# A change to a kernel

A Trainium2 kernel in raw Bass. Each change is traced through the code before it is run; then its result is given, and at the end why.

## The inputs

From the reference program:

~~~python
D_MODEL = 1024
BATCH = 1
SEQ = 256
DEPTH = 2
DEC_BATCH = 8
DEC_SEQ = 4
PAST_LEN = 2048
PAGE_SIZE = 128
MIX_A = D_MODEL // 2
SSM_GROUP = 16
NG_A = MIX_A // SSM_GROUP
SSM_STATE = 64
MIX_B = D_MODEL - MIX_A
HD_B = 64
NH_B = MIX_B // HD_B
CHUNK = 128
MIX_WIDTH = MIX_A + MIX_B
IN_WIDTH = MIX_A + 2 * MIX_B
D_FF = ((8 * D_MODEL // 3 + 63) // 64) * 64
N_EXPERTS = 8
TOP_K = 2
D_FF_EXPERT = D_FF // 2
N_DENSE = (DEPTH + 1) // 2
N_MOE = DEPTH // 2
EPS = 1e-6
DT_MIN = 1e-3
DT_MAX = 1e-1
kernel_name = "hybrid_s5_gmlp_decoder_step"
~~~

The reference program's inputs, by name, type and shape:

~~~text
x_prompt: float32 [1, 256, 1024]
x_sample: float32 [8, 4, 1024]
state_ssm_re: float32 [2, 8, 32, 64]
state_ssm_im: float32 [2, 8, 32, 64]
norm_mix: float32 [2, 1024]
w_in: float32 [2, 1024, 1536]
ssm_a_re: float32 [2, 32, 64]
ssm_a_im: float32 [2, 32, 64]
ssm_log_dt: float32 [2, 32]
ssm_b_re: float32 [2, 32, 64, 16]
ssm_b_im: float32 [2, 32, 64, 16]
ssm_c_re: float32 [2, 32, 16, 64]
ssm_c_im: float32 [2, 32, 16, 64]
ssm_d: float32 [2, 32, 16]
glu_w: float32 [2, 32, 16, 32]
glu_b: float32 [2, 32, 32]
sgu_w: float32 [2, 8, 128, 128]
sgu_b: float32 [2, 8, 128]
sgu_ln_g: float32 [2, 8, 64]
sgu_ln_b: float32 [2, 8, 64]
out_norm_a: float32 [2, 512]
out_norm_b: float32 [2, 512]
w_out: float32 [2, 1024, 1024]
norm_ffn: float32 [2, 1024]
ffn_w_gate: float32 [1, 1024, 2752]
ffn_w_up: float32 [1, 1024, 2752]
ffn_w_down: float32 [1, 2752, 1024]
router_w: float32 [1, 1024, 8]
router_b: float32 [1, 8]
moe_w_gate: float32 [1, 8, 1024, 1376]
moe_w_up: float32 [1, 8, 1024, 1376]
moe_w_down: float32 [1, 8, 1376, 1024]
norm_final: float32 [1024]
~~~

## The kernel

This version passes the check below. Parts that the changes do not touch are left out, as marked.

~~~python
from contextlib import ExitStack
import numpy as np
import concourse.bass as bass
from concourse import mybir
F32 = mybir.dt.float32
F32R = mybir.dt.float32r
I32 = mybir.dt.int32
U32 = mybir.dt.uint32
ALU = mybir.AluOpType
ACT = mybir.ActivationFunctionType
AX = mybir.AxisListType
P = 128
DEPTH = 2
DM = 1024
KT = DM // P
BS, LS = 8, 4
NSAMP = BS * LS
NPROMPT = 256
T = NSAMP + NPROMPT
# ... lines 20 to 23 left out
TILES = [(0, NSAMP), (NSAMP, P), (NSAMP + P, P)]
MIX = DM // 2
MT = MIX // P
IN_W = 3 * MIX
NG, GH, NST = 32, 16, 64
NP = NG // 2
# ... lines 30 to 32 left out
FT = 11
NE = 8
# ... lines 35 to 37 left out
MAXPASS = 3
# ... lines 39 to 51 left out
NCOL = _at
X_OUT = [0, 24]
# ... lines 54 to 63 left out
SLOT = 2 * FF
LEAD = KT
# ... lines 66 to 78 left out
def moe_by_pool(n):
    return n in POOL_LEAD if n < LEAD else (n - LEAD) % PER in POOL_STEPS
# ... lines 81 to 83 left out
def step_of(n, last=None):
# ... lines 85 to 89 left out
def bc(ap, n):
    return ap.unsqueeze(2).to_broadcast([ap.shape[0], ap.shape[1], n])
def rows(kk):
    return P if kk < FT - 1 else FF - P * (FT - 1)
def build(nc, x_d, consts_d, cols_d, misc_d, w_in_d, w_out_d, b_d, c_d, glu_d, ln_d, wst_d, wss_d,
# ... lines 95 to 97 left out
    with ctx:
        def sb(name, n, dt=F32):
            return ctx.enter_context(nc.sbuf_tensor(name, [P, n], dt))
        def sem(name):
            return ctx.enter_context(nc.semaphore(name))
# ... lines 103 to 108 left out
        G = sb("G", KT * IN_W)
# ... lines 110 to 114 left out
        _, wraw_d = over(("gap_raw", 8512, F32), ("wraw_d", SLOT, F32))
        hgb, _, wrnd_d = over(("hgb", 2 * KT * P, F32R), ("gap_rnd", 8512 - 2 * KT * P, F32), ("wrnd_d", SLOT, F32R))
        D = sb("D", FT * DM)
        Md, = over(("Md", 2 * FT * T + KT * T, F32R))
        Me, = over(("Me", 10016, F32R))
        M = sb("M", 11584)
# ... lines 121 to 124 left out
        cols = sb("cols", DEPTH * NCOL + 8)
# ... lines 126 to 132 left out
        eps = sb("eps", 1)
        ni_sb = sb("ni_sb", 1, I32)
        x = xb[:, :].rearrange("p (k t) -> p k t", t=T)
        h = hb[:, :].rearrange("p (k t) -> p k t", t=T)
        ident = consts[:, 0:P]
        upper = consts[:, P:2 * P]
        strict = consts[:, 2 * P:3 * P]
        iota = consts[:, 3 * P:4 * P]
        ones = consts[:, 4 * P:5 * P]
        rw = misc[:, 0:64].rearrange("p (k e) -> p k e", e=NE)
        rb = misc[:, 64:72]
        sbr = M[0:1, 10272:11328].rearrange("p (h t) -> p h t", h=NH)
        wssv = M[0:NSAMP, 11328:11584].rearrange("p (h t) -> p h t", h=NH)
        def col(l, name, i=0, n=1):
            return cols[:, l * NCOL + COLS[name][0] + i:l * NCOL + COLS[name][0] + i + n]
        w_in = G[:, :].rearrange("p (k f) -> p k f", f=IN_W)
        w_out = D[:, 0:KT * DM].rearrange("p (k f) -> p k f", f=DM)
# ... lines 150 to 175 left out
        Kt = M[:, 0:2048].rearrange("p (q s f) -> p q s f", q=MT, s=CH)
        rot = M[:, 2048:4096].rearrange("p (r n c) -> p r n c", r=2, n=NP)
        S = M[:, 4096:6432].rearrange("p (r n c) -> p r n c", r=2, n=NP)
        ua = M[:, 6432:7584].rearrange("p (q t) -> p q t", q=MT)
        ub = M[:, 7584:8736].rearrange("p (q t) -> p q t", q=MT)
        v = M[:, 8736:10272].rearrange("p (t f) -> p t f", t=3)
        sq2 = M[:, 0:KT * T].rearrange("p (k t) -> p k t", t=T)
        hid_h = Md[:, 0:FT * T].rearrange("p (m t) -> p m t", t=T)
# ... lines 184 to 189 stand in the diff
        het_l = Me[:, 7552:8960].rearrange("p (k s) -> p k s", k=FT)
        ye_h, ye_l = Me[:, 6144:7168], Me[:, 7552:8576]
        oh = Me[:, 8960:9728].rearrange("p (t s) -> p t s", t=3)
        sgt = Me[:, 9728:10016]
        he = M[:, 10016:11392]
        gslot = M[:, 11392:11393]
# ... lines 196 to 213 left out
        def dense_chunk(n):
# ... lines 215 to 220 left out
            return "down", kk, 0, rows(kk), DM
        def extent(step):
            return (rows(step[1]), DM) if step[0] == "down" else (P, FF)
        small = G[:, 11008:11168]
        lg = small[:, 0:24].rearrange("p (t e) -> p t e", t=3)
        m8 = small[:, 24:48].rearrange("p (t e) -> p t e", t=3)
        ixf = small[:, 48:72].rearrange("p (t e) -> p t e", t=3)
        mask = small[:, 72:96].rearrange("p (t e) -> p t e", t=3)
        gts = small[:, 96:120].rearrange("p (t e) -> p t e", t=3)
        e1 = small[:, 120:123]
        w0 = small[:, 123:126]
# ... lines 232 to 237 stand in the diff
        pos = postab[:, :].rearrange("p (t i) -> p t i", t=3)
        gat = gatetab[:, :].rearrange("p (t i) -> p t i", t=3)
# ... lines 240 to 245 stand in the diff
        mix_in = sem("mix_in")
        w_in_in = [sem(f"w_in_in{j}") for j in range(PIECES)]
        w_out_in = [sem(f"w_out_in{j}") for j in range(PIECES)]
        raw_in = [sem(f"raw_in{j}") for j in range(NRAW)]
        out_done = sem("out_done")
# ... lines 251 to 261 left out
        sq_ready = sem("sq_ready")
        ms_mm = sem("ms_mm")
        sd_ready = sem("sd_ready")
        h_ready = sem("h_ready")
        xadd = sem("xadd")
# ... lines 267 to 301 left out
        hh_ready = sem("hh_ready")
        hl_ready = sem("hl_ready")
        gu_mm = sem("gu_mm")
        silu_ready = sem("silu_ready")
        hid_ready = sem("hid_ready")
# ... lines 307 to 313 stand in the diff
        d_ready = sem("d_ready")
        e_ready = sem("e_ready")
        mask_ready = sem("mask_ready")
        pos_mm = sem("pos_mm")
        ni_ready = sem("ni_ready")
# ... lines 319 to 337 left out
        dve_chain = sem("dve_chain")
# ... lines 339 to 355 left out
        def _(sp):
            sp.dma_start(x, x_d).then_inc(x_in, 16)
            sp.dma_start(consts[:, :], consts_d).then_inc(const_in, 16)
            sp.dma_start(cols[:, :], cols_d).then_inc(const_in, 16)
            sp.dma_start(misc[:, :], misc_d).then_inc(const_in, 16)
            def load_in(l):
                src = w_in_d[l].rearrange("(k p) f -> p k f", p=P)
                for j, (k0, k1, f) in enumerate([(0, 4, 0), (4, KT, 0), (0, KT, 2 * MIX), (0, KT, MIX)]):
                    sp.dma_start(w_in[:, k0:k1, f:f + MIX], src[:, k0:k1, f:f + MIX]).then_inc(w_in_in[j], 16)
            def load_out(l):
                src = w_out_d[l].rearrange("(k p) f -> p k f", p=P)
                for j in range(PIECES):
                    sp.dma_start(w_out[:, 2 * j:2 * j + 2, :], src[:, 2 * j:2 * j + 2, :]).then_inc(w_out_in[j], 16)
            def raw_free(n):
                wait_low(sp, n - NRAW)
            load_in(0)
            for l in range(DEPTH):
                sp.wait_ge(bt_mm, 8 * (l + 1))
                sp.wait_ge(k_mm, l + 1)
                sp.wait_ge(cp_ready, l + 1)
                sp.wait_ge(rot_ready, l + 1)
                sp.wait_ge(st_ready, 4 * (l + 1))
                load_out(l)
                sp.wait_ge(ub_mm, 4 * (l + 1))
                if l == 0:
                    for n in range(DENSE):
# ... lines 382 to 385 left out
                        if kind == "down":
                            src = ffn_d_d[0, f0 + a * P:f0 + a * P + r, :]
                            dst = raw_slot(n)[0:r, 0:w]
                        else:
                            f0 += 2 * P * a
                            src = (ffn_g_d if kind == "gate" else ffn_u_d)[0].rearrange("(k p) f -> p k f", p=P)
                            if a < MPAIRS:
                                src = src[:, 4 * kh:4 * kh + 4, f0:f0 + 2 * P]
                                dst = raw_slot(n)[:, 0:w].rearrange("p (k f) -> p k f", k=4)
                            else:
                                src = src[:, :, f0:f0 + rows(FT - 1)]
                                dst = raw_slot(n)[:, 0:w].rearrange("p (k f) -> p k f", k=KT)
                        sp.dma_start(dst, src).then_inc(raw_in[n % NRAW], 16)
                    sp.wait_ge(chunk_used, DENSE)
                    load_in(1)
            def load_expert_chunk(e, row, step, n, i=None):
                kind, k = step
                r, w = extent(step)
                src = down_rows[bass.ds(row + k * P, r), :] if kind == "down" else (
                    moe_g_d if kind == "gate" else moe_u_d)[e, k * P:k * P + r, :]
                if n >= NSLOT:
                    sp.wait_ge(w_used, upto(i, 2 * PER, n - NSLOT + 1))
                sp.dma_start(raw_half(n)[0:r, 0:w], src).then_inc(w_in_slot[n % NSLOT], 16)
            for n in range(4):
                load_expert_chunk(0, 0, step_of(n), n)
            sp.wait_ge(y_mm, 4 * DEPTH)
            for n in range(4, 8):
                load_expert_chunk(0, 0, step_of(n), n)
            sp.wait_ge(glu_mm, 4 * DEPTH)
            load_expert_chunk(0, 0, step_of(8), 8)
            sp.wait_ge(ni_ready, 1)
            more = sp.value_load(ni_sb[0:1, 0:1], min_val=NE // 2 - 1, max_val=MAXPASS * NE // 2 - 1)
            def load_pair(i, last):
                experts = [(i * 2 + e) % NE for e in range(2 if last else 3)]
                rows_at = [sp.snap(experts[e] * FF) for e in range(2)]
                for n in range(NSLOT, NSLOT + 2 * PER - (PER - len(LAST_STEPS) + 1 if last else 0)):
                    step = step_of(n, LEAD + PER if last else None)
                    e = (n - LEAD) // PER + (step[0] == "gate")
                    load_expert_chunk(experts[e], rows_at[e % 2], step, n, i)
            with sp.Fori(0, more) as i:
# ... lines 426 to 432 stand in the diff
        def _(pool):
            n_chain = [0]
            def link(ins):
                n_chain[0] += 1
                ins.then_inc(pool_chain, 1)
                pool.wait_ge(pool_chain, n_chain[0])
            def low(n):
# ... lines 440 to 442 left out
                pool.tensor_tensor(lo[0:r, 0:w], raw_slot(n)[0:r, 0:w], hi[0:r, 0:w].bitcast(F32),
                                   ALU.subtract).then_inc(lo_pool, 1)
            def moe_low(n, i=None, last=None):
                r, w = extent(step_of(n, last))
                hi, lo = halves(n)
                pool.wait_ge(w_hi, upto(i, 2 * PER, n + 1))
                pool.tensor_tensor(lo[0:r, 0:w], raw_half(n)[0:r, 0:w], hi[0:r, 0:w].bitcast(F32),
                                   ALU.subtract).then_inc(w_lo_pool, 1)
            for l in range(DEPTH):
# ... lines 452 to 459 left out
                pool.dma_start(M[0:NSAMP, 11328:11584], wss_d[l]).then_inc(mix_in, 16)
                pool.dma_start(M[0:1, 10272:11328], sbias_d[l:l + 1, :]).then_inc(mix_in, 16)
                for r in range(2):
                    pool.dma_start(S[:, r, :, 0:NCS], h0_d[l, :, r]).then_inc(mix_in, 16)
                pool.memset(M[:, 0:2048], 0.0).then_inc(set_ready, 1)
# ... lines 465 to 514 left out
                pool.dma_start(vn_d[l], v[0:NSAMP, 0, :]).then_inc(vn_out, 16)
# ... lines 516 to 521 left out
            pool.wait_ge(fin_out, 32 * DEPTH)
            pool.wait_ge(vn_out, 16 * DEPTH)
# ... lines 524 to 526 left out
            pool.wait_ge(ni_ready, 1)
# ... lines 528 to 536 left out
        def _(act):
            def squares(src, dst, k0, wait):
                for k in range(src.shape[1]):
                    wait(k)
                    act.activation(dst[:, k0 + k, :], src[:, k, :], ACT.Square).then_inc(sq_ready, 1)
            def root(n, b, width, slot):
                act.wait_ge(ms_mm, n + 1)
                act.activation(rs[:, slot * T:(slot + 1) * T], bank(b), ACT.Sqrt, bias=eps[:, 0:1],
                               scale=1.0 / width).then_inc(sd_ready, 1)
            def high(n):
# ... lines 547 to 550 left out
                act.activation(split_slot(n)[0][0:r, 0:w], raw_slot(n)[0:r, 0:w], ACT.Copy).then_inc(hi_done, 1)
            def moe_high(n, i=None, last=None):
                r, w = extent(step_of(n, last))
                act.wait_ge(w_in_slot[n % NSLOT], upto(i, 16 * (2 * PER // NSLOT), 16 * (n // NSLOT + 1)))
                act.activation(halves(n)[0][0:r, 0:w], raw_half(n)[0:r, 0:w], ACT.Copy).then_inc(w_hi, 1)
            def hidden_act(hf, p):
# ... lines 557 to 562 left out
                act.activation(buf, ps[0:r, 4 * (p % 2):4 * (p % 2) + nb, 0:T], ACT.Silu).then_inc(silu_ready, 1)
                act.wait_ge(hid_ready, n + 1)
                act.activation(hid_h[0:r, 2 * p:2 * p + nb, :], buf, ACT.Copy).then_inc(hidh_ready, 1)
            act.wait_ge(dve_chain, 1)
            for l in range(DEPTH):
# ... lines 568 to 570 left out
                else:
                    squares(x, h, 0, lambda k: act.wait_ge(xadd, X_DENSE[1] + k + 1))
# ... lines 573 to 576 left out
                act.activation(sv(0), col(l, "log_dt", 0, 16), ACT.Exp).then_inc(dt_ready, 1)
                act.wait_ge(th_ready, l + 1)
                act.activation(sv(3), sv(1), ACT.Exp)
                act.activation(sv(4), sv(1), ACT.Exp, scale=float(CH)).then_inc(mag_ready, 1)
# ... lines 581 to 583 left out
                for q in range(MT):
                    act.wait_ge(ua_mm, 4 * l + q + 1)
                    act.activation(ua[:, q, :], bank(q), ACT.Copy).then_inc(ua_ready, 1)
# ... lines 587 to 596 left out
                for t, (_, n) in enumerate(TILES):
                    act.wait_ge(v_mm, 3 * l + t + 1)
                    act.activation(v[0:n, t, :], ps[0:n, t, :], ACT.Gelu_apprx_tanh).then_inc(v_ready, 1)
                for n in range(2 * MT):
                    r, q = divmod(n, MT)
                    act.wait_ge(bt_mm, 8 * l + n + 1)
                    act.activation(BT[:, r, 4 * q:4 * q + 4, :],
                                   ps[:, n % 4, :].rearrange("p (n s) -> p n s", n=4),
                                   ACT.Copy).then_inc(bt_ready, 1)
# ... lines 606 to 611 left out
                for q in range(MT):
                    act.wait_ge(ub_mm, 4 * l + q + 1)
                    act.activation(ub[:, q, :], bank(q), ACT.Gelu_apprx_tanh).then_inc(ub_ready, 1)
                for q in range(MT):
                    act.wait_ge(y_mm, 4 * l + q + 1)
                    act.activation(ua[:, q, :], bank((q + 1) % 4), ACT.Gelu_apprx_tanh).then_inc(y_ready, 1)
                for q in range(MT):
# ... lines 619 to 621 left out
                    act.activation(sg[:, (q % 2) * T:(q % 2 + 1) * T], bank(2 if q % 2 == 0 else 0),
                                   ACT.Tanh, bias=hb2[:, 4 * l + q:4 * l + q + 1],
                                   scale=0.5).then_inc(th2_ready, 1)
                squares(ub, h, MT, lambda k: act.wait_ge(yb_ready, 4 * l + k + 1))
                squares(ua, h, 0, lambda k: act.wait_ge(ya_ready, 4 * l + k + 1))
                root(4 * l + 1, 4, MIX, 1)
                root(4 * l + 2, 5, MIX, 0)
                if l == 0:
                    high(0)
# ... lines 631 to 639 stand in the diff
                    act.wait_ge(wo_mm, 8)
                    for n in range(5, DENSE + NSPLIT):
                        if n >= NSPLIT:
                            hf, c = divmod(n - NSPLIT, HALF_CHUNKS)
                            if c < 4 * MPAIRS and c % 4 == 3:
                                hidden_act(hf, c // 4)
                            elif c == 4 * MPAIRS + 1:
# ... lines 647 to 660 stand in the diff
                return ps[:, (4, 3, 5, 4)[r], :].rearrange("p (k s) -> p k s", s=2 * P)
            for r in range(4):
                act.wait_ge(gather_mm, r + 1)
                both = ps[:, 3 + r, :].rearrange("p (k s) -> p k s", s=2 * P)
                act.activation(hg_h[0][:, 2 * r:2 * r + 2, :], both[:, :, 0:P], ACT.Copy)
                act.activation(hg_h[1][:, 2 * r:2 * r + 2, :], both[:, :, P:2 * P], ACT.Copy).then_inc(hgh_ready, 1)
            for n in range(LEAD, LEAD + ACT_AHEAD):
                moe_high(n)
            act.wait_ge(ni_ready, 1)
            more = act.value_load(ni_sb[0:1, 0:1], min_val=NE // 2 - 1, max_val=MAXPASS * NE // 2 - 1)
            def one(i, a, last, final):
                n0, steps, end = expert(a, last)
                d0 = steps.index(("down", 0))
                ends = LEAD + PER if final else None
                for q in range(len(steps)):
                    if q == 0:
                        act.wait_ge(w_used, upto(i, 2 * PER, n0))
                        for b, (f0, f1) in enumerate(FCH):
                            act.activation(he[:, f0:f1], ps[:, b, 0:f1 - f0], ACT.Silu).then_inc(esilu_ready, 1)
                    if q == KT and a == 1 and not last:
                        act.wait_ge(w_used, upto(i, 2 * PER, n0 + KT))
                        act.activation(hg_h[1], stage, ACT.Copy).then_inc(hgbh_ready, 1)
# ... lines 683 to 692 left out
                    if a == 0 and not final and q - d0 in (5, 6, 9, 10):
                        r = (5, 6, 9, 10).index(q - d0)
                        act.wait_ge(gather_mm, i * 4 + 4 + r + 1)
                        act.activation(stage[:, 2 * r:2 * r + 2, :], gathered(r)[:, :, P:2 * P], ACT.Copy)
                        act.activation(hg_h[0][:, 2 * r:2 * r + 2, :], gathered(r)[:, :, 0:P], ACT.Copy).then_inc(hgh_ready, 1)
                    if q == d0 + FT:
                        output_act(i, a, n0 + q)
                    if (n := n0 + q + ACT_AHEAD) < (ends + len(LAST_STEPS) if final else n + 1):
                        moe_high(n, i, ends)
                if last:
                    output_act(i, a, n0 + len(steps))
            def output_act(i, a, used):
                act.wait_ge(w_used, upto(i, 2 * PER, used))
                act.wait_ge(sgt_ready, each(i, a, 1, 1))
                for b in range(2):
                    act.activation(ye_h[:, 512 * b:512 * b + 512], ps[:, 6 + b, :], ACT.Copy,
                                   scale=gslot).then_inc(yeh_ready, 1)
            with act.Fori(0, more) as i:
                for a in range(2):
                    one(i, a, False, False)
            for a in range(2):
# ... lines 714 to 720 stand in the diff
                for k in range(n):
                    pe.wait_ge(sq_ready, need + k + 1)
                    mm = pe.matmul(bank(b), ones, src[:, k0 + k, :], start=(k == 0), stop=(k == n - 1))
                mm.then_inc(ms_mm, 1)
            def split_mm(out, w_hi, w_lo, x_hi, x_lo, start, stop):
# ... lines 726 to 729 left out
            for l in range(DEPTH):
                mean_sum(h, 0, KT, 0, 24 * l)
                for q in range(MT):
                    for k in range(KT):
                        if q == 0:
                            pe.wait_ge(h_ready, 24 * l + k + 1)
                            pe.wait_ge(w_in_in[k // 4], 16 * (l + 1))
                        mm = pe.matmul(bank(q), w_in[:, k, q * P:(q + 1) * P], h[:, k, :],
# ... lines 738 to 788 left out
                for ft in range(MT):
                    for hh in range(2):
# ... lines 791 to 800 left out
                        for t in range(1, 3):
                            t0 = TILES[t][0]
# ... lines 803 to 806 left out
                for q in range(MT):
# ... lines 808 to 812 left out
                    for s in range(CH):
                        pe.matmul(yv[:, :, s:CH], Kt[:, q, s, :], uv[:, :, 0:CH - s],
                                  start=(s == 0), stop=False, skip_group_check=True)
                    for r in range(2):
                        for j in range(CH):
                            for pp in range(4):
                                n = 4 * q + pp
                                mm = pe.matmul(yv[32 * pp:32 * pp + 32, :, j], CPX[:, r, n, j + 1, :],
                                               S[:, r, n, 0:NCH], start=False,
                                               stop=(r == 1), skip_group_check=True)
                    mm.then_inc(y_mm, 1)
                for q in range(MT):
                    pe.wait_ge(y_ready, 4 * (l + 1))
                    if q >= 2:
                        pe.wait_ge(ya_ready, 4 * l + q - 1)
                    for z in range(2):
                        b = [1, 2][z] if q % 2 == 0 else [3, 0][z]
                        mm = pe.matmul(bank(b), glu[:, q, z, :], ua[:, q, :], start=True, stop=True)
                    mm.then_inc(glu_mm, 1)
# ... lines 832 to 849 stand in the diff
                            if p >= 2:
                                pe.wait_ge(hid_ready, (MPAIRS + 1) * hf + p - 1)
                            elif hf:
                                pe.wait_ge(xadd, X_DENSE[0] + 4 * (p + 1))
                            nb, r, nk = (2, P, 4) if p < MPAIRS else (1, rows(FT - 1), KT)
                            for z in range(2):
                                for k0 in range(0, KT, nk):
# ... lines 857 to 859 left out
                                    for m in range(nb):
                                        for k in range(nk):
                                            if n == 0 and m == 0 or n == 1 and m == 0:
                                                pe.wait_ge(hl_ready, k0 + k + 1)
                                            f = slice(m * P, m * P + r)
                                            mm = split_mm(ps[0:r, 4 * (p % 2) + 2 * z + m, 0:T],
# ... lines 866 to 870 left out
                        for kk in range(FT):
# ... lines 872 to 875 left out
                            for m in range(KT):
                                if kk == 0 and m % 4 == 0:
                                    pe.wait_ge(hid_ready, (MPAIRS + 1) * hf + MPAIRS + m // 4)
                                f = slice(m * P, (m + 1) * P)
                                mm = split_mm(bank(m), w_hi[0:r, f], w_lo[0:r, f], hid_h[0:r, kk, :],
                                              hid_l[0:r, kk, :], kk == 0, kk == FT - 1)
                                if kk == FT - 1 and m < KT - 1:
# ... lines 883 to 900 stand in the diff
                    lhs = strict[0:w, 0:n] if u == t else ones[0:w, 0:n]
                    pe.matmul(ps[0:n, 7, 8 * t:8 * t + 8], lhs, mask[0:w, u, :], start=(u == 0), stop=(u == t))
            for u, (_, w) in enumerate(TILES):
                mm = pe.matmul(ps[:, 7, 24:32], ones[0:w, :], mask[0:w, u, :], start=(u == 0), stop=(u == 2))
            mm.then_inc(pos_mm, 1)
            pe.wait_ge(tokl_ready, 6)
            def gather(r, b):
                for k in (2 * r, 2 * r + 1):
                    for t in (1, 2, 0):
                        n = TILES[t][1]
                        for z, part in enumerate((tok_h, tok_l)):
                            mm = pe.matmul(bank(b, 2 * P, (k % 2) * 2 * P), part[0:n, t, k * P:(k + 1) * P],
                                           oh[0:n, t, :], start=(t == 1 and z == 0), stop=(t == 0 and z == 1))
                mm.then_inc(gather_mm, 1)
            def gate_or_up(n, i, hg, k, b0):
                wait_halves(pe, n, i)
                w_hi, w_lo = halves(n)
                for b, (f0, f1) in enumerate(FCH):
                    o = ps[:, b0 + b, 0:f1 - f0]
# ... lines 920 to 927 left out
            def scatter(k, i, a, gathers):
# ... lines 929 to 935 left out
                elif k >= 5:
                    pe.wait_ge(xadd, each(i, a, 8, X_MOE + k - 1))
# ... lines 938 to 940 left out
                pe.matmul(bank(b), ye_l[:, f], sgt, start=False, stop=True).then_inc(sc_mm, 1)
# ... lines 942 to 948 left out
            pe.wait_ge(ni_ready, 1)
            more = pe.value_load(ni_sb[0:1, 0:1], min_val=NE // 2 - 1, max_val=MAXPASS * NE // 2 - 1)
            def one(i, a, last, final):
                n0, steps, _ = expert(a, last)
                gathers = a == 0 and not final
                for q, (kind, k) in enumerate(steps):
                    if q == 0:
                        pe.wait_ge(xadd, each(i, a, 8, X_MOE - 8 + 3))
# ... lines 957 to 974 left out
                    if kind == "down":
                        if k == 0:
                            pe.wait_ge(xadd, each(i, a, 8, X_MOE))
# ... lines 978 to 991 left out
                        if k == 1:
                            pe.wait_ge(goh_ready, each(i, a, 1, 1))
                            for t in (1, 2, 0):
                                t0, n = TILES[t]
# ... lines 996 to 1019 left out
        def _(dve):
            n_chain = [0]
            def link(ins):
                n_chain[0] += 1
                ins.then_inc(dve_chain, 1)
                dve.wait_ge(dve_chain, n_chain[0])
            def tt(o, a, b, op):
                return dve.tensor_tensor(o, a, b, op)
            def normalise(n, slot, pairs):
                dve.wait_ge(sd_ready, n)
                r = rs[:, slot * T:(slot + 1) * T]
                link(dve.reciprocal(r, r))
                for dst, src, gain in pairs:
                    dve.scalar_tensor_tensor(dst, src, gain, r, ALU.mult, ALU.mult).then_inc(h_ready, 1)
            def add_to_x(k, b):
                tt(x[:, k, :], x[:, k, :], bank(b), ALU.add).then_inc(xadd, 1)
            def low(n):
# ... lines 1037 to 1039 left out
                tt(lo[0:r, 0:w], raw_slot(n)[0:r, 0:w], hi[0:r, 0:w].bitcast(F32), ALU.subtract).then_inc(lo_dve, 1)
            def moe_low(n, i=None, last=None):
                r, w = extent(step_of(n, last))
                hi, lo = halves(n)
                dve.wait_ge(w_hi, upto(i, 2 * PER, n + 1))
                tt(lo[0:r, 0:w], raw_half(n)[0:r, 0:w], hi[0:r, 0:w].bitcast(F32), ALU.subtract).then_inc(w_lo_dve, 1)
            def hidden_dve(hf, p):
# ... lines 1047 to 1051 left out
                tt(buf, buf, ps[0:r, b0:b0 + nb, 0:T], ALU.mult).then_inc(hid_ready, 1)
                dve.wait_ge(hidh_ready, n + 1)
                tt(hid_l[0:r, 2 * p:2 * p + nb, :], buf, hid_h[0:r, 2 * p:2 * p + nb, :].bitcast(F32),
                   ALU.subtract).then_inc(hidl_ready, 1)
# ... lines 1056 to 1059 left out
            for l in range(DEPTH):
# ... lines 1061 to 1073 left out
                dve.tensor_scalar(sv(6), sv(6), TWO_PI / 4, None, ALU.add).then_inc(ang_ready, 1)
# ... lines 1075 to 1144 left out
                for t, (_, n) in enumerate(TILES):
# ... lines 1146 to 1148 left out
                    tt(v[0:n, t, :], v[0:n, t, :], lnb[0:n, :], ALU.add).then_inc(vn_ready, 1)
# ... lines 1150 to 1167 left out
                for q in range(MT):
# ... lines 1169 to 1191 left out
                    tt(oi, oi, v4(tmp), ALU.add).then_inc(st_ready, 1)
# ... lines 1193 to 1206 left out
                for ft in range(MT):
                    dve.wait_ge(sgu_mm, 4 * l + ft + 1)
                    dve.wait_ge(ub_ready, 4 * l + ft + 1)
                    tt(ub[:, ft, :], ub[:, ft, :], bank(4 + ft), ALU.mult).then_inc(yb_ready, 1)
                for q in range(MT):
                    dve.wait_ge(th2_ready, 4 * l + q + 1)
                    s_ = sg[:, (q % 2) * T:(q % 2 + 1) * T]
                    link(dve.tensor_scalar(s_, s_, 0.5, 0.5, ALU.mult, ALU.add))
                    dve.scalar_tensor_tensor(ua[:, q, :], bank(1 if q % 2 == 0 else 3), col(l, "glu_b1", q), s_,
                                             ALU.add, ALU.mult).then_inc(ya_ready, 1)
                dve.wait_ge(ya_ready, 4 * (l + 1))
                dve.wait_ge(yb_ready, 4 * (l + 1))
                for slot, n in ((1, 2), (0, 3)):
                    dve.wait_ge(sd_ready, 4 * l + n)
                    last = dve.reciprocal(rs[:, slot * T:(slot + 1) * T], rs[:, slot * T:(slot + 1) * T])
                link(last)
                for k in range(KT):
                    src, gain = (ua, "out_norm_a") if k < MT else (ub, "out_norm_b")
                    slot = 0 if k < MT else 1
                    dve.scalar_tensor_tensor(h[:, k, :], src[:, k % MT, :], col(l, gain, k % MT),
                                             rs[:, slot * T:(slot + 1) * T],
                                             ALU.mult, ALU.mult).then_inc(h_ready, 1)
# ... lines 1229 to 1239 stand in the diff
                        tt(h_l[:, k, :], h[:, k, :], h_h[:, k, :].bitcast(F32), ALU.subtract).then_inc(hl_ready, 1)
                    for n in range(5, DENSE + NSPLIT):
                        if n >= NSPLIT:
                            hf, c = divmod(n - NSPLIT, HALF_CHUNKS)
                            if c < 4 * MPAIRS and c % 4 == 3:
# ... lines 1245 to 1247 left out
                            elif c == HALF_CHUNKS - 1:
                                for m in range(KT):
                                    if m < KT - 1:
                                        dve.wait_ge(dn_mm, (KT - 1) * hf + m + 1)
                                    else:
                                        dve.wait_ge(chunk_used, HALF_CHUNKS * (hf + 1))
                                    dve.wait_ge(xadd, X_DENSE[0] + 8 * hf)
                                    add_to_x(m, m)
# ... lines 1256 to 1321 stand in the diff
                        last = dve.tensor_scalar(oh[0:n, t, a * P:(a + 1) * P], iota[0:n, :],
                                                 pos[0:n, t, bass.ds(i + a, 1)], None, ALU.is_equal)
                last.then_inc(oh_ready, 1)
            def gated_one_hots(i):
                for t, (_, n) in enumerate(TILES):
                    last = dve.tensor_scalar(goh[0:n, t, :], iota[0:n, :], pos[0:n, t, bass.ds(i, 1)],
                                             gat[0:n, t, bass.ds(i, 1)], ALU.is_equal, ALU.mult)
                last.then_inc(goh_ready, 1)
            def output_dve(i, a):
                for b in range(2):
                    f = slice(512 * b, 512 * b + 512)
                    dve.wait_ge(yeh_ready, each(i, a, 2, b + 1))
                    dve.scalar_tensor_tensor(ye_l[:, f], ps[:, 6 + b, :], gslot, ye_h[:, f].bitcast(F32),
                                             ALU.mult, ALU.subtract).then_inc(yel_ready, 1)
            def add_scattered(k, i, a):
                dve.wait_ge(sc_mm, each(i, a, 8, k + 1))
# ... lines 1338 to 1343 stand in the diff
                dve.wait_ge(hgh_ready, r + 1)
                tt(hg_l[0][:, k, :], both[:, :, 0:P], hg_h[0][:, k, :].bitcast(F32), ALU.subtract).then_inc(hgl_ready, 1)
                last = tt(hg_l[1][:, k, :], both[:, :, P:2 * P], hg_h[1][:, k, :].bitcast(F32), ALU.subtract)
            last.then_inc(hgbl_ready, 1)
            for n in range(LEAD, LEAD + LOW_AHEAD):
                if not moe_by_pool(n):
                    moe_low(n)
            dve.wait_ge(ni_ready, 1)
            more = dve.value_load(ni_sb[0:1, 0:1], min_val=NE // 2 - 1, max_val=MAXPASS * NE // 2 - 1)
            def one(i, a, last, final):
                n0, steps, _ = expert(a, last)
                d0 = steps.index(("down", 0))
                gathers = a == 0 and not final
                ends = LEAD + PER if final else None
                for q in range(len(steps)):
# ... lines 1359 to 1363 left out
                    if q == KT:
                        for b, (f0, f1) in enumerate(FCH):
# ... lines 1366 to 1370 left out
                            tt(he[:, f0:f1], he[:, f0:f1], ps[:, 3 + b, 0:f1 - f0], ALU.mult).then_inc(he_ready, 1)
                    if q == KT + 1 and a == 1 and not last:
                        dve.wait_ge(hgbh_ready, i + 1)
                        tt(hg_l[1], stage, hg_h[1].bitcast(F32), ALU.subtract).then_inc(hgbl_ready, 1)
# ... lines 1375 to 1386 left out
                    if q == d0 + 2:
                        dve.wait_ge(gtr_mm, each(i, a, 1, 1))
                        dve.tensor_reduce(gslot, bank(3), AX.X, ALU.add)
                        dve.tensor_scalar(sgt, bank(3), 0.0, None, ALU.is_gt).then_inc(sgt_ready, 1)
                    if gathers and q - d0 in (5, 6, 9, 10):
                        r = (5, 6, 9, 10).index(q - d0)
                        k = slice(2 * r, 2 * r + 2)
                        both = ps[:, (4, 3, 5, 4)[r], :].rearrange("p (k s) -> p k s", s=2 * P)
                        dve.wait_ge(hgh_ready, i * 4 + 4 + r + 1)
                        tt(hg_l[0][:, k, :], both[:, :, 0:P], hg_h[0][:, k, :].bitcast(F32),
                           ALU.subtract).then_inc(hgl_ready, 1)
# ... lines 1398 to 1403 left out
                    if not moe_by_pool(n) and (not final or n < ends + len(LAST_STEPS)):
                        moe_low(n, i, ends)
# ... lines 1406 to 1408 left out
                    add_scattered(m, i, a)
            with dve.Fori(0, more) as i:
                for a in range(2):
                    one(i, a, False, False)
# ... lines 1413 to 1419 stand in the diff
def _pair_blocks(a):
    out = np.zeros((P, NP, 2 * GH), np.float32)
    for g in range(2):
        out[g * NST:(g + 1) * NST, :, g * GH:(g + 1) * GH] = a[g::2].transpose(1, 0, 2)
# ... lines 1424 to 1426 left out
def kernel(**inputs):
# ... lines 1428 to 1431 left out
    tokens = np.concatenate([w["x_sample"].reshape(NSAMP, DM), w["x_prompt"].reshape(NPROMPT, DM)])
    d = {}
    d["x"] = tokens.T.reshape(KT, P, T).transpose(1, 0, 2)
# ... lines 1435 to 1438 left out
    cols = []
# ... lines 1440 to 1491 left out
    sp = np.asarray(res["out_sp"]).reshape(DEPTH, 2, NST, 2, NP)
    ss = np.asarray(res["out_ss"]).reshape(DEPTH, 2, NST, 2, NP, BS)
    sp = sp.transpose(3, 0, 4, 1, 2).reshape(2, DEPTH, 1, NG, NST)
# ... lines 1495 to 1499 left out
~~~

## The check

Each version is built for the chip and then run in the instruction-level simulator with its race detector on. The run must end, and the outputs must be finite and agree with the reference within bounds. A version can fail by a data race, a semaphore race, a deadlock, NaN or inf, wrong values, a read of memory that it has not written, or a refusal by the build. The simulator fills memory that was never written with NaN and refuses most reads of bytes that still belong to an earlier tile.

## Change 1, to the kernel above

~~~diff
--- before.py
+++ after.py
@@ -184,6 +184,7 @@
         hid_l = Md[:, FT * T:2 * FT * T].rearrange("p (m t) -> p m t", t=T)
         h_h = Md[:, 2 * FT * T:].rearrange("p (k t) -> p k t", t=T)
         h_l = hbr[:, :].rearrange("p (k t) -> p k t", t=T)
+        xg = M[:, 6144:6144 + KT * T].rearrange("p (k t) -> p k t", t=T)
         tok_h = Me[:, 0:3072].rearrange("p (t f) -> p t f", t=3)
         tok_l = Me[:, 3072:6144].rearrange("p (t f) -> p t f", t=3)
         het_h = Me[:, 6144:7552].rearrange("p (k s) -> p k s", k=FT)
@@ -232,6 +233,11 @@
         w1 = small[:, 126:129]
         cn = small[:, 129:132]
         r8 = small[:, 136:160].rearrange("p (t e) -> p t e", t=3)
+        first = G[:, 11352:11376].rearrange("p (t e) -> p t e", t=3)
+        place = G[:, 11376:11400].rearrange("p (t e) -> p t e", t=3)
+        rms = G[:, 11400:11403]
+        inv = G[:, 11404:11407]
+        warm = G[:, 11408:11409]
         ixv = G[:, 11168:11192].bitcast(U32).rearrange("p (t e) -> p t e", t=3)
         postab = G[:, 11192:11192 + 3 * TAB]
         gatetab = G[:, 11272:11272 + 3 * TAB]
@@ -240,6 +246,9 @@
         ps = ctx.enter_context(nc.psum_tensor("ps", [P, 8, 512], F32))
         def bank(b, n=T, at=0):
             return ps[:, b, at:at + n]
+        def tok_bank(n):
+            t, half = divmod(n, 2)
+            return ps[0:TILES[t][1], (2, 1, 3, 4, 5, 6)[n], :], slice(half * 512, half * 512 + 512)
         x_in = sem("x_in")
         const_in = sem("const_in")
         prep_in = sem("prep_in")
@@ -307,7 +316,10 @@
         hidh_ready = sem("hidh_ready")
         hidl_ready = sem("hidl_ready")
         dn_mm = sem("dn_mm")
+        xg_ready = sem("xg_ready")
         lg_mm = sem("lg_mm")
+        rms_ready = sem("rms_ready")
+        inv_ready = sem("inv_ready")
         htok_mm = sem("htok_mm")
         tokh_ready = sem("tokh_ready")
         tokl_ready = sem("tokl_ready")
@@ -426,7 +438,7 @@
                 load_pair(i, False)
             load_pair(more, True)
             for k in range(KT):
-                sp.wait_ge(h_ready, 48 + k + 1)
+                sp.wait_ge(h_ready, 40 + k + 1)
                 sp.dma_start(y_d[:, k, :], h[:, k, :]).then_inc(out_done, 16)
             sp.wait_ge(out_done, 16 * KT)
         @block.gpsimd
@@ -631,9 +643,16 @@
                     act.wait_ge(y_mm, 4)
                     for n in range(1, 5):
                         high(n)
-                squares(x, sq2, 0, lambda k: act.wait_ge(xadd, X_OUT[l] + k + 1))
-                root(4 * l + 3, 6, DM, 0)
+                if l:
+                    for n in range(4):
+                        moe_high(n)
+                for k in range(KT):
+                    act.wait_ge(xadd, X_OUT[l] + k + 1)
+                    act.activation(sq2[:, k, :], x[:, k, :], ACT.Square).then_inc(sq_ready, 1)
+                    if l and k < 4:
+                        moe_high(k + 4)
                 if l == 0:
+                    root(3, 6, DM, 0)
                     for k in range(KT):
                         act.wait_ge(h_ready, 16 + k + 1)
                         act.activation(h_h[:, k, :], h[:, k, :], ACT.Copy).then_inc(hh_ready, 1)
@@ -647,14 +666,15 @@
                                 hidden_act(hf, MPAIRS)
                         if n < DENSE:
                             high(n)
-            for n in range(LEAD):
-                moe_high(n)
+            act.wait_ge(lg_mm, 1)
+            act.activation(rms, ps[:, 7, 24:27], ACT.Sqrt, bias=eps[:, 0:1], scale=1.0 / DM).then_inc(rms_ready, 1)
+            act.activation(warm, eps[:, 0:1], ACT.Exp)
             act.wait_ge(vn_out, 32)
+            act.wait_ge(inv_ready, 1)
             for n in range(6):
-                t = n // 2
-                act.wait_ge(htok_mm, n + 1)
-                act.activation(tok_h[0:TILES[t][1], t, (n % 2) * 512:(n % 2 + 1) * 512],
-                               ps[0:TILES[t][1], n + 1, :], ACT.Copy).then_inc(tokh_ready, 1)
+                src, f = tok_bank(n)
+                t, w = n // 2, TILES[n // 2][1]
+                act.activation(tok_h[0:w, t, f], src, ACT.Copy, scale=inv[0:w, t:t + 1]).then_inc(tokh_ready, 1)
             act.wait_ge(d_ready, 1)
             act.activation(e1, cn, ACT.Exp).then_inc(e_ready, 1)
             def gathered(r):
@@ -714,7 +734,7 @@
                 one(more, a, a == 1, True)
             act.wait_ge(xadd, 16 * more + (X_MOE + 16))
             squares(x, h, 0, lambda k: None)
-            root(8, 0, DM, 0)
+            root(7, 0, DM, 0)
         @block.tensor
         def _(pe):
             def mean_sum(src, k0, n, b, need):
@@ -832,18 +852,37 @@
                 pe.wait_ge(yb_ready, 4 * (l + 1))
                 mean_sum(h, MT, MT, 4, 24 * l + 8)
                 mean_sum(h, 0, MT, 5, 24 * l + 12)
+                def route(k):
+                    pe.wait_ge(xg_ready, k + 1)
+                    pe.wait_ge(sq_ready, 24 * l + 16 + k + 1)
+                    for t in range(3) if k < 4 else (1, 2):
+                        out, _ = tok_bank(2 * t + k // 4)
+                        t0, n = TILES[t]
+                        pe.transpose(out[:, (k % 4) * P:(k % 4 + 1) * P], xg[:, k, t0:t0 + n], ident)
+                    for t in (1, 0, 2):
+                        t0 = TILES[t][0] if t else 0
+                        pe.matmul(ps[:, 7, 8 * t:8 * t + 8], xg[:, k, t0:t0 + P], rw[:, k, :],
+                                  start=(k == 0 and t == 1), stop=(k == KT - 1), skip_group_check=True)
+                    for t in range(3):
+                        t0 = TILES[t][0] if t else 0
+                        mm = pe.matmul(ps[:, 7, 24 + t:25 + t], sq2[:, k, t0:t0 + P], ones[:, 0:1],
+                                       start=False, stop=(k == KT - 1), skip_group_check=True)
+                    return mm
+                banks = 2 if l else 4
                 for m in range(KT):
-                    if m >= 4:
-                        pe.wait_ge(xadd, X_OUT[l] + m - 3)
+                    if m >= banks:
+                        pe.wait_ge(xadd, X_OUT[l] + m - banks + 1)
                     for k in range(KT):
                         if m == 0:
                             pe.wait_ge(h_ready, 24 * l + 8 + k + 1)
                             pe.wait_ge(w_out_in[k // 2], 16 * (l + 1))
-                        mm = pe.matmul(bank(m % 4), w_out[:, k, m * P:(m + 1) * P], h[:, k, :],
+                        mm = pe.matmul(bank(m % banks), w_out[:, k, m * P:(m + 1) * P], h[:, k, :],
                                        start=(k == 0), stop=(k == KT - 1))
                     mm.then_inc(wo_mm, 1)
-                mean_sum(sq2, 0, KT, 6, 24 * l + 16)
+                    if l and m:
+                        route(m - 1)
                 if l == 0:
+                    mean_sum(sq2, 0, KT, 6, 16)
                     for hf in range(2):
                         n = HALF_CHUNKS * hf
                         for p in range(MPAIRS + 1):
@@ -883,18 +922,11 @@
                                     mm.then_inc(dn_mm, 1)
                             mm.then_inc(chunk_used, 1)
                             n += 1
-            pe.wait_ge(h_ready, 48)
-            for t, (t0, n) in enumerate(TILES):
-                for k in range(KT):
-                    mm = pe.matmul(ps[0:n, 0, 8 * t:8 * t + 8], h[:, k, t0:t0 + n], rw[:, k, :],
-                                   start=(k == 0), stop=(k == KT - 1))
-            mm.then_inc(lg_mm, 1)
-            for n in range(6):
-                t0, w = TILES[n // 2]
-                for k in range(4):
-                    mm = pe.transpose(ps[0:w, n + 1, k * P:(k + 1) * P], h[:, 4 * (n % 2) + k, t0:t0 + w], ident)
-                mm.then_inc(htok_mm, 1)
-            pe.wait_ge(mask_ready, 3)
+            pe.wait_ge(xg_ready, KT)
+            for k in range(4, KT):
+                pe.transpose(tok_bank(1)[0][:, (k % 4) * P:(k % 4 + 1) * P], xg[:, k, 0:NSAMP], ident)
+            route(KT - 1).then_inc(lg_mm, 1)
+            pe.wait_ge(mask_ready, 1)
             for t, (t0, n) in enumerate(TILES):
                 for u in range(t + 1):
                     w = TILES[u][1]
@@ -1229,11 +1261,23 @@
                 for n in range(0 if l else 5):
                     if not by_pool(n):
                         low(n)
+                if l:
+                    for ap in (small[:, :], postab[:, :], gatetab[:, :]):
+                        last = dve.memset(ap, 0.0)
+                    link(last)
+                    lows = [n for n in range(LEAD) if not moe_by_pool(n)]
                 for m in range(KT):
                     dve.wait_ge(wo_mm, 8 * l + m + 1)
-                    add_to_x(m, m % 4)
-                dve.wait_ge(xadd, X_OUT[l] + 8)
-                normalise(4 * l + 4, 0, [(h[:, k, :], x[:, k, :], col(l, "norm_ffn", k)) for k in range(KT)])
+                    add_to_x(m, m % (2 if l else 4))
+                    if l:
+                        dve.wait_ge(xadd, X_OUT[1] + m + 1)
+                        dve.tensor_scalar(xg[:, m, :], x[:, m, :], col(1, "norm_ffn", m), None,
+                                          ALU.mult).then_inc(xg_ready, 1)
+                        if m < len(lows):
+                            moe_low(lows[m])
+                if l == 0:
+                    dve.wait_ge(xadd, X_OUT[0] + 8)
+                    normalise(4, 0, [(h[:, k, :], x[:, k, :], col(0, "norm_ffn", k)) for k in range(KT)])
                 if l == 0:
                     for k in range(KT):
                         dve.wait_ge(hh_ready, k + 1)
@@ -1256,66 +1300,35 @@
                         if n < DENSE and not by_pool(n):
                             low(n)
                     dve.wait_ge(xadd, X_DENSE[1] + 8)
-            for ap in (small[:, :], postab[:, :], gatetab[:, :]):
-                last = dve.memset(ap, 0.0)
-            link(last)
-            for n in range(LEAD):
-                if not moe_by_pool(n):
-                    moe_low(n)
-            dve.wait_ge(lg_mm, 1)
-            for t, (_, n) in enumerate(TILES):
-                last = tt(lg[0:n, t, :], ps[0:n, 0, 8 * t:8 * t + 8], rb[0:n, :], ALU.add)
-            link(last)
-            for t, (_, n) in enumerate(TILES):
-                last = dve.max(m8[0:n, t, :], lg[0:n, t, :])
-            link(last)
-            for t, (_, n) in enumerate(TILES):
-                dve.max_index(ixv[0:n, t, :], m8[0:n, t, :], lg[0:n, t, :])
-            tt(cn, m8[:, :, 1], m8[:, :, 0], ALU.subtract).then_inc(d_ready, 1)
-            dve.wait_ge(e_ready, 1)
-            dve.wait_ge(d_ready, 1)
-            link(dve.tensor_scalar(w0, e1, 1.0, None, ALU.add))
-            link(dve.reciprocal(w0, w0))
-            link(tt(w1, w0, e1, ALU.mult))
-            i8 = iota[:, 0:NE]
-            for t, (_, n) in enumerate(TILES):
-                last = dve.tensor_copy(ixf[0:n, t, 0:2], ixv[0:n, t, 0:2])
-            link(last)
-            for t, (_, n) in enumerate(TILES):
-                i0, i1 = ixf[0:n, t, 0:1], ixf[0:n, t, 1:2]
-                dve.tensor_scalar(mask[0:n, t, :], i8[0:n, :], i0, None, ALU.is_equal)
-                last = dve.tensor_scalar(r8[0:n, t, :], i8[0:n, :], i1, None, ALU.is_equal)
-            link(last)
-            for t, (_, n) in enumerate(TILES):
-                tt(mask[0:n, t, :], mask[0:n, t, :], r8[0:n, t, :], ALU.add).then_inc(mask_ready, 1)
-            for t, (_, n) in enumerate(TILES):
-                last = dve.tensor_scalar(gts[0:n, t, :], i8[0:n, :], ixf[0:n, t, 0:1], w0[0:n, t:t + 1],
-                                         ALU.is_equal, ALU.mult)
-            link(last)
-            for t, (_, n) in enumerate(TILES):
-                last = dve.scalar_tensor_tensor(gts[0:n, t, :], r8[0:n, t, :], w1[0:n, t:t + 1], gts[0:n, t, :],
+            dve.wait_ge(rms_ready, 1)
+            dve.reciprocal(inv, rms).then_inc(inv_ready, 1)
+            dve.wait_ge(inv_ready, 1)
+            for t in range(3):
+                last = dve.scalar_tensor_tensor(lg[:, t, :], ps[:, 7, 8 * t:8 * t + 8], inv[:, t:t + 1], rb,
                                                 ALU.mult, ALU.add)
             link(last)
+            for t in range(3):
+                last = dve.max(m8[:, t, :], lg[:, t, :])
+            link(last)
+            for t in range(3):
+                dve.max_index(ixv[:, t, :], m8[:, t, :], lg[:, t, :])
+            tt(cn, m8[:, :, 1], m8[:, :, 0], ALU.subtract).then_inc(d_ready, 1)
+            dve.wait_ge(d_ready, 1)
+            link(dve.tensor_copy(ixf[:, :, 0:2], ixv[:, :, 0:2]))
+            i8 = iota[:, 0:NE].unsqueeze(1).to_broadcast([P, 3, NE])
+            tt(first, i8, bc(ixf[:, :, 0], NE), ALU.is_equal)
+            link(tt(r8, i8, bc(ixf[:, :, 1], NE), ALU.is_equal))
+            tt(mask, first, r8, ALU.add).then_inc(mask_ready, 1)
+            dve.wait_ge(mask_ready, 1)
+            link(dve.tensor_scalar(place, mask, 1000.0, -1000.0, ALU.mult, ALU.add))
             for n in range(6):
-                t, f = n // 2, slice((n % 2) * 512, (n % 2 + 1) * 512)
-                w = TILES[t][1]
+                src, f = tok_bank(n)
+                t, w = n // 2, TILES[n // 2][1]
                 dve.wait_ge(tokh_ready, n + 1)
-                tt(tok_l[0:w, t, f], ps[0:w, n + 1, :], tok_h[0:w, t, f].bitcast(F32),
-                   ALU.subtract).then_inc(tokl_ready, 1)
-            dve.wait_ge(mask_ready, 3)
+                dve.scalar_tensor_tensor(tok_l[0:w, t, f], src, inv[0:w, t:t + 1], tok_h[0:w, t, f].bitcast(F32),
+                                         ALU.mult, ALU.subtract).then_inc(tokl_ready, 1)
             dve.wait_ge(pos_mm, 1)
-            link(dve.tensor_reduce(cn[:, 0:1], ps[:, 7, 24:32], AX.X, ALU.max))
-            dve.tensor_scalar(cn[:, 1:2], cn[:, 0:1], 128.0, 4.0, ALU.is_gt, ALU.mult)
-            link(dve.tensor_scalar(cn[:, 2:3], cn[:, 0:1], 256.0, 4.0, ALU.is_gt, ALU.mult))
-            link(tt(cn[:, 1:2], cn[:, 1:2], cn[:, 2:3], ALU.add))
-            dve.tensor_scalar(ni_sb[:, :], cn[:, 1:2], 3.0, None, ALU.add).then_inc(ni_ready, 1)
-            for t, (_, n) in enumerate(TILES):
-                link(dve.tensor_scalar(r8[0:n, t, :], mask[0:n, t, :], 1000.0, -1000.0, ALU.mult, ALU.add))
-                link(tt(r8[0:n, t, :], r8[0:n, t, :], ps[0:n, 7, 8 * t:8 * t + 8], ALU.add))
-                for r in range(MAXPASS):
-                    dve.tensor_scalar(pos[0:n, t, NE * r:NE * r + NE], r8[0:n, t, :], -128.0 * r, None, ALU.add)
-                    last = dve.tensor_copy(gat[0:n, t, NE * r:NE * r + NE], gts[0:n, t, :])
-            link(last)
+            link(tt(pos[:, :, 0:NE], place, ps[:, 7, 0:24].rearrange("p (t e) -> p t e", t=3), ALU.add))
             def one_hots(i):
                 for a in range(2):
                     for t, (_, n) in enumerate(TILES):
@@ -1338,6 +1351,23 @@
                 dve.wait_ge(xadd, each(i, a, 8, X_MOE - 8 + k + 1))
                 add_to_x(k, SCATTER_BANK[k])
             one_hots(0)
+            for r in range(1, MAXPASS):
+                dve.tensor_scalar(pos[:, :, NE * r:NE * r + NE], pos[:, :, 0:NE], -128.0 * r, None, ALU.add)
+            dve.wait_ge(e_ready, 1)
+            link(dve.tensor_scalar(w0, e1, 1.0, None, ALU.add))
+            link(dve.reciprocal(w0, w0))
+            link(tt(w1, w0, e1, ALU.mult))
+            tt(gts, first, bc(w0, NE), ALU.mult)
+            link(tt(r8, r8, bc(w1, NE), ALU.mult))
+            link(tt(gts, gts, r8, ALU.add))
+            for r in range(MAXPASS):
+                last = dve.tensor_copy(gat[:, :, NE * r:NE * r + NE], gts)
+            link(last)
+            link(dve.tensor_reduce(cn[:, 0:1], ps[:, 7, 24:32], AX.X, ALU.max))
+            dve.tensor_scalar(cn[:, 1:2], cn[:, 0:1], 128.0, 4.0, ALU.is_gt, ALU.mult)
+            link(dve.tensor_scalar(cn[:, 2:3], cn[:, 0:1], 256.0, 4.0, ALU.is_gt, ALU.mult))
+            link(tt(cn[:, 1:2], cn[:, 1:2], cn[:, 2:3], ALU.add))
+            dve.tensor_scalar(ni_sb[:, :], cn[:, 1:2], 3.0, None, ALU.add).then_inc(ni_ready, 1)
             for r in range(4):
                 both = ps[:, 3 + r, :].rearrange("p (k s) -> p k s", s=2 * P)
                 k = slice(2 * r, 2 * r + 2)
@@ -1413,7 +1443,7 @@
             for a in range(2):
                 one(more, a, a == 1, True)
             dve.wait_ge(xadd, 16 * more + (X_MOE + 16))
-            normalise(9, 0, [(h[:, k, :], x[:, k, :], cols[:, DEPTH * NCOL + k:DEPTH * NCOL + k + 1])
+            normalise(8, 0, [(h[:, k, :], x[:, k, :], cols[:, DEPTH * NCOL + k:DEPTH * NCOL + k + 1])
                              for k in range(KT)])
 def _by_feature(a, n):
     return a.reshape(n, P).T
~~~

### Trace

1. The diff, hunk by hunk.
- `xg`: M[:, 6144:8448].
- `first`, `place`, `rms`, `inv`, `warm`: G 11352 to 11409.
- `tok_bank`: n = 0..5 maps to PSUM banks 2, 1, 3, 4, 5, 6.
- Semaphores `xg_ready`, `rms_ready`, `inv_ready`.
- SP: the `h_ready` threshold drops from 48 to 40.
- ACT: early `moe_high` in layer 1; `root(4l+3)` only for l = 0; `rms`, `warm`, scaled `tok_h`; final `root(7)`.
- PE: `route(k)`, two banks for layer 1's output projection, old logits and transposes removed, `mask_ready` 3 becomes 1.
- DVE: earlier memsets, `xg`, interleaved `moe_low`, whole-tile routing, gates and `ni_ready` after `one_hots(0)`, final `normalise(8)`.

2. Counters after the removal of layer 1's FFN norm. `h_ready`: layer 0 gives 24 and layer 1 gives 8 + 8, so 40, then the final 8. SP's `40 + k + 1` fits, and `pe.wait_ge(h_ready, 48)` is gone. `ms_mm`: four in layer 0, three in layer 1, and the final sum makes 8; `root(7, ...)` waits for 8. `sd_ready`: 7 then 8, and `normalise(8, ...)` waits for 8. `sq_ready` still rises by 24 a layer, since the squares remain. `route` waits for 24 + 16 + k + 1, from 41 to 48, which matches the ACT loop. All agree.

3. What does `xg` overwrite? M 6144:8448 meets S (to 6432), `ua` (6432:7584) and `ub` (to 8736); `v` starts at 8736 and is clear. DVE writes `xg[:, m]` only after `wo_mm` 8l+m+1. That matmul waited for every `h_ready` up to 40, so DVE had finished reading `ua` and `ub`. DVE had also waited for `sd_ready`, which follows ACT's squares. PE's reads of `ua` and S precede in `glu_mm` and `y_mm`. A DMA of S is possible in the omitted GpSimd lines. Layer 0, however, writes `h_h` (Md 6336:8640) with only `h_ready` waits printed. Md and Me appear to overlay M, so this touches S's tail at the same phase. Nothing printed shows a live read of S; the omitted lines decide the rest.

4. Overlays of M afterwards. `tok_h` (Me 0:3072) lies over `sq2`, and `tok_l` (3072:6144) stops where `xg` starts. ACT writes `tok_h` after `lg_mm`, which is attached to the last matmul of `route(7)`, so every `sq2` and `xg` read is complete. `het_h` and `ye_h` at 6144 come much later, after the gathers. The `vn_out` wait before `tok_h` remains, and DVE's `oh` writes over `v` follow `tokh_ready`, so the order carries over.

5. G's tail. The memsets and new fields lie in what was w_in (k = 7). DVE reaches the memset after `th2_ready` 8 and `ya_ready`, which follow `glu_mm`; PE's w_in matmuls precede those. If `TAB` is at most 26, as the 80 columns between `postab` and `gatetab` require, `gatetab` ends at 11350, below 11352. The raw slots appear to end at 4·2752 = 11008, where `small` begins. `rms`, `inv`, `first` and `place` are written over all 128 partitions before being read. No memset is needed for them.

6. PSUM during the projection. With `banks = 2`, m = 0 and 1 use banks 0 and 1; m = 2 waits for `xadd` 25, when bank 0 has been read; m = 7 waits for `xadd` 30, when m = 5's bank 1 has been read. `tok_bank(1)` is bank 1: would transposes collide with the projection? For k < 4, t = 0 goes to bank 2. For k ≥ 4, `for t in range(3) if k < 4 else (1, 2)` omits t = 0. The omitted four run after `pe.wait_ge(xg_ready, KT)`, and `xg` 7 follows the last `xadd`, so bank 1 is drained. Banks 2 to 6 were last read by ACT and DVE before `h_ready` 40, for which m = 0 waited. Closed.

7. Accumulation in bank 7. At k = 0 the t = 1 matmul is first, with start, and its stationary operand `xg[:, k, 32:160]` writes all 128 partitions; the Trainium skill's PSUM page says such a start clears the bits of the whole bank in every quadrant written. Then t = 0 and t = 2 (columns 0:8, 16:24) and the three sums (24:27) find clear bits and overwrite. From k = 1 everything adds. Transposes go to other banks. t = 0 uses tokens 0..127, so partitions 32..127 hold finite spare values and no byte stays unwritten. The operands are F32, the width-1 moving operand included; nothing printed forbids it.

8. Deadlock across ACT, DVE and PE? ACT does `moe_high` 0..3 with data that SP loads after `ub_mm`. Then, for k, it waits for `xadd` 24+k+1, squares, and does `moe_high(k + 4)`. DVE at m adds, writes `xg`, and does `moe_low(lows[m])`, which waits for `w_hi` n+1. A chunk n ≥ 4 needs ACT's k = n−4, so n ≤ m + 4 is required. Since `lows[m]` exceeds m by the number of pool chunks before it, this holds with at most four in `POOL_LEAD`. That set's definition is omitted. Chunks 4..7 are loaded after `y_mm` 8, already met. `route(m-1)` needs `xg` and squares of m−1, both reachable after `wo_mm` of m−1. No printed cycle.

9. Early `moe_high`: could its destination be live w_out in D? The layout of `halves` is omitted. Layer 0 runs `high(0)` to `high(4)` at this same point, before its projection has ended, and begins chunk 5 only after `act.wait_ge(wo_mm, 8)`. Five full split slots are therefore free of w_out. Chunks from `LEAD` on stay after the projection. Nothing printed makes it overlap.

10. Routing. ACT reads bank 7 columns 24:27 after `lg_mm` and signals `rms_ready`; DVE waits for it, so the two do not read the bank together. `inv` goes through `inv_ready`, and ACT also waits for it before using it as `scale`. `lg` = raw·inv + rb with tokens on partitions: right, because the gain sits in `xg` and the mean is per token. `ixv` is read after `d_ready`, incremented by the op after the `max_index` calls on the strict-FIFO VectorE. `first`, `r8` and `mask` have [P, 3, 8] shapes through `bc` and `unsqueeze(1)`. `i8` is defined before use.

11. Positions. PE waits for `mask_ready` 1, incremented once by the single full `tt`. Its starts in bank 7 follow all reads of logits and `rms`. It reads only `mask[0:w, u]`, so spare rows do not count. DVE then reads `ps[:, 7, 0:24]`; t = 0's upper rows are old finite logits and the consumers use 0:n. `pos` pass 0 is linked before `one_hots(0)`, which needs only columns 0 and 1. Passes 1 and 2 are written later from the linked columns, before `ni_ready`.

12. Late gates and `ni_ready`. `e1` was computed by ACT from `cn`; DVE overwrites `cn` only after `e_ready`. `e_ready` follows ACT's six `tok_h` copies, which need `inv_ready`, so no cycle. The reduce of bank 7 comes late; meanwhile PE's gathers use banks 3 to 6, after `tokl_ready` 6, and printed gate banks begin at `b0`, with down output in 6 and 7 after the `ni_ready` wait as far as printed. `gatetab` is linked before `ni_ready` and first read in `gated_one_hots`. The token copies use `tok_bank(n)` on DVE only after ACT's `tokh_ready` n+1; ACT's copy from that bank has then finished.

13. Weighing. No fault follows from a printed line. Two residual risks rest on omitted definitions: the size of `POOL_LEAD` (step 8) and the split-slot layout (step 9). The riskiest new access is the reuse of bank 1 for late transposes, closed by `pe.wait_ge(xg_ready, KT)`; next is bank 7's shared accumulation, closed by `start=(k == 0 and t == 1)` over full partitions. The forecast is that the version passes.

Verdict before the run: it passes the check (chance of passing: 82 in 100).

### Result

The version passed the check. It also gave the right result on a Trainium2 chip.

## Why change 1 passed

A near version failed with a data race:

~~~text
RaceCondition: Single-core race (core 0)
WRITE(G) without proper synchronization with prior op READ(G) which is Activation instruction #282, but this WRITE is only synchronized with Activation instructions through #281.
Prior Instruction I-2101 : ACT Activation wait:S[d_ready]>=1 out=[dt.float32@G_set+11128:[[12288, 128], [1, 3]]] in=[dt.float32@G_set+11137:[[12288, 128], [1, 3]], 0, 1, 0] func=ActivationFunctionType.Exp  update:S[e_ready]++1
Current Instruction I-8112 : DVE TensorReduce out=[dt.float32@G_set+11137:[[12288, 128], [1, 1]]] in=[dt.float32@ps_set+3608:[[4096, 128], [1, 8]]] op=AluOpType.max axis=AxisListType.X  update:S[dve_chain]++1
~~~

From that version to this one:

~~~diff
--- before.py
+++ after.py
@@ -1352,9 +1352,4 @@
                 add_to_x(k, SCATTER_BANK[k])
             one_hots(0)
-            link(dve.tensor_reduce(cn[:, 0:1], ps[:, 7, 24:32], AX.X, ALU.max))
-            dve.tensor_scalar(cn[:, 1:2], cn[:, 0:1], 128.0, 4.0, ALU.is_gt, ALU.mult)
-            link(dve.tensor_scalar(cn[:, 2:3], cn[:, 0:1], 256.0, 4.0, ALU.is_gt, ALU.mult))
-            link(tt(cn[:, 1:2], cn[:, 1:2], cn[:, 2:3], ALU.add))
-            dve.tensor_scalar(ni_sb[:, :], cn[:, 1:2], 3.0, None, ALU.add).then_inc(ni_ready, 1)
             for r in range(1, MAXPASS):
                 dve.tensor_scalar(pos[:, :, NE * r:NE * r + NE], pos[:, :, 0:NE], -128.0 * r, None, ALU.add)
@@ -1369,4 +1364,9 @@
                 last = dve.tensor_copy(gat[:, :, NE * r:NE * r + NE], gts)
             link(last)
+            link(dve.tensor_reduce(cn[:, 0:1], ps[:, 7, 24:32], AX.X, ALU.max))
+            dve.tensor_scalar(cn[:, 1:2], cn[:, 0:1], 128.0, 4.0, ALU.is_gt, ALU.mult)
+            link(dve.tensor_scalar(cn[:, 2:3], cn[:, 0:1], 256.0, 4.0, ALU.is_gt, ALU.mult))
+            link(tt(cn[:, 1:2], cn[:, 1:2], cn[:, 2:3], ALU.add))
+            dve.tensor_scalar(ni_sb[:, :], cn[:, 1:2], 3.0, None, ALU.add).then_inc(ni_ready, 1)
             for r in range(4):
                 both = ps[:, 3 + r, :].rearrange("p (k s) -> p k s", s=2 * P)
~~~

The change holds at a buffer with two uses. `cn` (three columns, G from 11137 in the message) first carries the logit difference that ACT reads in `act.activation(e1, cn, ACT.Exp).then_inc(e_ready, 1)`. Later it is scratch for the pass count, beginning with `link(dve.tensor_reduce(cn[:, 0:1], ps[:, 7, 24:32], AX.X, ALU.max))`. That overwrite must follow ACT's read.

The change moved `dve.wait_ge(e_ready, 1)` from before the token work to after `one_hots(0)`. In the passing version the count block stands after that wait, so ACT's read has finished before the reduce writes.

The near version put the same five lines directly after `one_hots(0)`, ahead of the wait. Its message names the pair: Activation I-2101 reading G+11137 and incrementing `e_ready`, and DVE TensorReduce I-8112 writing G+11137. DVE's knowledge of ACT reached instruction #281, while the Exp is #282. The sixth `tokh_ready` wait likely gave that limit, since the sixth `tok_h` copy is printed just before the Exp and its `d_ready` wait.

The rule comes from the message: a write must be synchronized with a prior read on another engine. The architecture page agrees that engines synchronize only through semaphores. In the version before the change, `dve.wait_ge(e_ready, 1)` preceded the reduce and protected `cn`.

The trace in hindsight. The forecast was right. Step 12 decided it: "DVE overwrites `cn` only after `e_ready`", the order missing in the near version. Step 13 ranked bank 1 as riskiest and did not name `cn`.

Step 5's 4·2752 = 11008 fits the printed code: FF is defined in an omitted line, but `rows(FT - 1)` is FF − 1280 and cannot exceed 128 partitions, so FF is not `D_FF` (2752); `D_FF_EXPERT` computes to 1376, the width of `he`, and `SLOT = 2 * FF` is then 2752.

Steps 3, 8 and 9 rested on omitted lines: the GpSimd accesses, `POOL_LEAD` and `halves`. Step 5 also inferred the bound on `TAB`. The pass shows no race, deadlock or overlap there in the simulated run; the chip run gave the right result.

To carry over. When a change moves a semaphore wait later on a queue, check every write left or placed ahead of it that reuses a buffer whose earlier read, on another engine, that wait covered.
